# A change to a kernel

A Trainium2 kernel in raw Bass. Each change is traced through the code before it is run; then its result is given, and at the end why.

## The inputs

From the reference program:

~~~python
D_MODEL = 1024
BATCH = 1
SEQ = 512
DEPTH = 1
HEAD_DIM = 128
MIX_WIDTH = D_MODEL
GDN_WIDTH = MIX_WIDTH // 2
RET_WIDTH = MIX_WIDTH - GDN_WIDTH
GDN_HEADS = GDN_WIDTH // HEAD_DIM
RET_HEADS = RET_WIDTH // HEAD_DIM
SHORT_CONV = 4
FFN_CONV = 3
D_FF = ((8 * D_MODEL // 3 + 255) // 256) * 256
CHUNK = 64
RET_ROPE_BASE = 10000.0
EPS = 1e-6
IN_SPLITS = (GDN_WIDTH, GDN_WIDTH, GDN_WIDTH, GDN_WIDTH, GDN_HEADS, GDN_HEADS,
             RET_WIDTH, RET_WIDTH, RET_WIDTH, RET_WIDTH)
IN_COLS = 4 * GDN_WIDTH + 2 * GDN_HEADS + 4 * RET_WIDTH
DEPTH_2 = 2
HEAD_DIM_2 = 64
Q_HEADS = 8
KV_HEADS = 2
GROUP = Q_HEADS // KV_HEADS
ATTN_WIDTH = Q_HEADS * HEAD_DIM_2
KV_WIDTH = KV_HEADS * HEAD_DIM_2
WINDOW = 128
BLOCK = 128
POOL_WIDTH = D_MODEL - ATTN_WIDTH
POOL_WINDOWS = (2, 4, 8, 16)
POOL_GROUPS = len(POOL_WINDOWS)
POOL_GC = POOL_WIDTH // POOL_GROUPS
EVEN_IN = ATTN_WIDTH + 2 * KV_WIDTH + ATTN_WIDTH + POOL_WIDTH + POOL_WIDTH
CONV_WIDTH = D_MODEL
CONV_K = 31
def setup_inputs(seed=0):
    out = dict(first_inputs(seed))
    for name, value in second_inputs(seed + 1).items():
        if name != "x":
            out[name + "_2"] = value
    return out
def setup_inputs(seed=0):
    import zlib
    import numpy as np
    out = dict(_drawn_inputs(seed))
    spreads = {}
    factors = {'gdn_norm_w': 4.504, 'mlp_norm_w': 2.939, 'a_sinks_2': 3.802, 'c_ln_b_2': 4.766}
    for name, (base, spread) in spreads.items():
        noise = np.random.default_rng([zlib.crc32(name.encode()), seed]).standard_normal(out[name].shape)
        drawn = base * np.exp(spread * noise) if base else spread * noise
        out[name] = __import__('jax').numpy.asarray(drawn.astype(out[name].dtype))
    for name, factor in factors.items():
        out[name] = (out[name] * factor).astype(out[name].dtype)
    return out
~~~

## The kernel

This version passes the check below. Parts that the changes do not touch are left out, as marked.

~~~python
import math
from contextlib import ExitStack
import numpy as np
import concourse.bass as bass
from concourse import mybir
P = 128
S = 512
D = 1024
KT = D // P
NB = S // P
H = 4
GW = H * P
IN_COLS = 8 * GW + 2 * H
DFF = 2816
FT = DFF // P
EPS = 1e-6
EVEN_IN = 2304
QH = 8
HD2 = 64
CK = 31
NEG = -1e30
F32 = mybir.dt.float32
F32R = mybir.dt.float32r
ACT = mybir.ActivationFunctionType
ALU = mybir.AluOpType
AX = mybir.AxisListType
MUL, ADD, SUB = ALU.mult, ALU.add, ALU.subtract
VECS = [("attn_norm_w", 8), ("mlp_norm_w", 8), ("final_norm_w", 8), ("pre0", 8), ("pre1", 8),
        ("post0", 8), ("post1", 8), ("pool_scale", 4), ("dw_b", 8), ("ln_g", 8), ("ln_b", 8),
        ("gdn_norm_w", 1)]
VEC_AT, _n = {}, 0
for _name, _rows in VECS:
    VEC_AT[_name] = _n
    _n += _rows
NVEC = _n
U1, U2, U3, U4, U5, U6, U7, U8 = 0, 32, 40, 84, 108, 126, 134, 158
UNITS = 166
# ... lines 38 to 44 stand in the diff
WIDE = (12, U8, U8 + 4)
def unit_half(n):
    for q in QUADS:
        if 0 <= n - 2 * q < 8:
            return q + (n - 2 * q) % 4, (n - 2 * q) // 4
    return n // 2, n % 2
def halves_when_done(u):
    for q in QUADS:
        if 0 <= u - q < 4:
            return 2 * q + 5 + u - q
    for q in WIDE:
        if 0 <= u - q < 4:
            return 2 * q + 8
    return 2 * u + 2
def wide(u):
    return any(0 <= u - q < 4 for q in WIDE)
def split_when_free(p):
    return 4 * p - 2 if 2 * (p - 2) in QUADS else 4 * (p - 1)
def loads_before(p):
    n = 0
    for q in range(p % 2, p + 1, 2):
        n += 3 if U6 <= 2 * q < U7 else 2
# ... lines 67 to 69 left out
def build(nc, a, const, out):
    ctx = ExitStack()
    with ctx:
# ... lines 73 to 81 left out
        AR = 65536
        G = 204800
        IDENT = at("ident", [P, P], F32, G)
        ONES = at("ones", [P, P], F32, G + 512)
# ... lines 86 to 93 left out
        KQ = at("kq", [P, H, 2, S], F32, AR)
# ... lines 95 to 98 left out
        GT = at("gates", [P, 8, S], F32, AR + 32768)
        M = at("m", [P, NB * H, P], F32, AR + 32768)
# ... lines 101 to 108 left out
        RR = at("rr", [P, H, S], F32, AR + 73728)
# ... lines 110 to 145 left out
        ACTS = at("mlp_act", [P, FT, 2, S], F32R, AR + 49152)
# ... lines 147 to 176 left out
        DG = at("tap_diag", [P, sum(PE_TAPS), P], F32, AR + 16384)
# ... lines 178 to 182 left out
        PS = ctx.enter_context(nc.psum_tensor("ps", [P, 8, S], F32))
        MX = PS[:, 4:8, :]
# ... lines 185 to 187 left out
        bank_free = sem("bank_free")
        op_src, op_hi, op_lo = sem("op_src"), sem("op_hi"), sem("op_lo")
        sq_ready, acc_done = sem("sq_ready"), sem("acc_done")
        stat_filled, rstd_ready = sem("stat_filled"), sem("rstd_ready")
        dchain, achain, gchain = sem("dve_step"), sem("act_step"), sem("pool_step")
# ... lines 193 to 206 left out
        g_filled, m_ready, qk_filled = sem("g_filled"), sem("m_ready"), sem("qk_filled")
# ... lines 208 to 214 left out
        rsq_ready, rssq_filled, rr_ready = sem("ret_sq"), sem("ret_ssq_filled"), sem("ret_rstd")
        tok_filled, tokv_ready, tokk_ready = sem("tok_filled"), sem("tok_v_ready"), sem("tok_k_ready")
# ... lines 217 to 219 left out
        so_filled, o_ready, s_ready = sem("so_filled"), sem("gdn_o_ready"), sem("state_ready")
        gate_done = sem("gate_silu")
# ... lines 222 to 227 left out
        ff_prod, ff_hi, ff_lo = sem("ff_product"), sem("ff_hi"), sem("ff_lo")
# ... lines 229 to 245 left out
        def _(sp):
# ... lines 247 to 326 left out
            for p in range(U5 // 2, U6 // 2):
                free_slot(p)
                j = p - U5 // 2
# ... lines 330 to 337 left out
                if j == 0:
                    sp.wait_ge(half_done, 2 * U5)
# ... lines 340 to 346 left out
            for p in range(U6 // 2, U7 // 2):
                free_slot(p)
                c0 = (p - U6 // 2) * 256
# ... lines 350 to 355 left out
            for p in range(U7 // 2, U7 // 2 + 8):
                free_slot(p)
                j = p - U7 // 2
                pair(p, p % 2, w7, (j // 2) * 256 + (j % 2) * D)
                if j == 2:
                    sp.wait_ge(op_src, 40)
                    sp.dma_start(WPOST[:, :], a["post_norm_2"][1:2, :].broadcast_to([P, D])) \
                        .then_inc(wpost_in, 16)
            for p in range(U7 // 2 + 8, U8 // 2):
                free_slot(p)
                pair(p, p % 2, w7, 2 * D + (p - U7 // 2 - 8) * 256)
# ... lines 367 to 377 left out
        def half_k(n):
            u = unit_half(n)[0]
            return 3 if U4 <= u < U5 and ((u - U4) // 2) % 3 == 2 else 4
        def by_heads(n):
            u = unit_half(n)[0]
            return U5 <= u < U5 + 4 or U5 + 6 <= u < U5 + 10
# ... lines 384 to 397 left out
        def _(gp):
# ... lines 399 to 408 left out
            nc.gpsimd.memset(ONES[:, :], 1.0).then_inc(ones_ready, 1)
# ... lines 410 to 425 left out
            gp.wait_ge(m_ready, 1)
# ... lines 427 to 440 left out
            for u in range(U4, UNITS):
                unit(u)
                k = u - U7 - 2
                if 0 <= k < KT:
                    if k == 0:
                        gp.wait_ge(half_done, 2 * U7)
                        gp.wait_ge(par_ready, 4)
                    n0, n1 = sum(PE_TAPS[:k]), sum(PE_TAPS[:k + 1])
# ... lines 449 to 451 left out
                                            .broadcast_to([P, n1 - n0, P]), MUL).then_inc(diag_ready, 1)
        @block.scalar
        def _(act):
            steps = [0]
            def step(ins):
                steps[0] += 1
                ins.then_inc(achain, 1)
                act.wait_ge(achain, steps[0])
            def split_hi(n, i=None):
                p = unit_half(n)[0] // 2
                if n >= UNITS * 2:
                    return
                if i is None:
                    act.wait_ge(raw_in[p % 2], 16 * loads_before(p))
                    if n >= 4:
                        act.wait_ge(half_done, n - 3)
                else:
                    act.wait_ge(raw_in[p % 2], i * 32 + 16 * loads_before(p))
                    act.wait_ge(half_done, i * 8 + n - 3)
                nc.scalar.activation(ring_half(WH, n), raw_half(n), ACT.Copy).then_inc(w_hi, 1)
# ... lines 472 to 480 stand in the diff
                if k >= 2:
                    if st == 6:
                        act.wait_ge(ln_added, k - 1)
                    else:
                        act.wait_ge(acc_done, 8 * acc_round(st) + k - 1)
                nc.scalar.activation(dst, src, ACT.Square).then_inc(sq_ready, 1)
            def stat(st):
                if st == 6:
                    act.wait_ge(ln_added, KT)
                else:
                    act.wait_ge(stat_filled, acc_round(st) + 1)
                step(nc.scalar.activation(RSTD[:, :], PS[:, 6 if st == 6 else 7, :], ACT.Ln,
                                          bias=CB[:, 0:1], scale=1.0 / D))
                nc.scalar.activation(RSTD[:, :], RSTD[:, :], ACT.Exp, scale=-0.5).then_inc(rstd_ready, 1)
            act.wait_ge(par_ready, 1)
            act.wait_ge(ones_ready, 5)
            for k in range(KT):
                act.wait_ge(op_src, k + 1)
                operand_hi(SC[:, k % 2, :], XA[:, k, 0, :], vec("attn_norm_w", k))
                square(0, k, SC[:, k % 2, :], SC[:, 2 + k % 2, :])
                if k % 2 == 1 and k < 7:
                    split_hi(k // 2)
            def tile_silu(u):
                act.wait_ge(conv_ready, u + 1)
                d = KQ[:, u % 4, u // 4, :] if u < 8 else V[:, u - 8, :]
                nc.scalar.activation(d, d, ACT.Silu).then_inc(silu_done, 1)
            def values(c):
                act.wait_ge(tok_filled, 2 * c + 2)
                for h in range(H):
                    nc.scalar.activation(VB[:, h, :], PS[:, 5, h * P:(h + 1) * P], ACT.Copy,
                                         scale=BETA[:, 4 * c + h:4 * c + h + 1]).then_inc(tokv_ready, 1)
# ... lines 512 to 515 left out
            def outputs(c):
                act.wait_ge(so_filled, 2 * c + 1)
                nc.scalar.activation(KQ[:, :, 1, c * P:(c + 1) * P],
                                     PS[:, 6, :].rearrange("p (h i) -> p h i", h=H), ACT.Copy) \
                    .then_inc(o_ready, 1)
# ... lines 521 to 528 left out
            def ret_norm(r):
                act.wait_ge(rssq_filled, r + 1)
                rr = RR[:, 2 * r:2 * r + 2, :]
                step(nc.scalar.activation(rr, MX[:, 0:2, :], ACT.Ln, bias=CB[:, 0:1], scale=1.0 / P))
                nc.scalar.activation(rr, rr, ACT.Exp, scale=-0.5).then_inc(rr_ready, 1)
            for u in range(U1, U2):
# ... lines 535 to 539 left out
                if u == 12:
                    act.wait_ge(silu_done, 8)
                    nc.scalar.activation(SQ4[:, :, :], KQ[:, :, 0, :], ACT.Square).then_inc(sqk, 1)
# ... lines 543 to 550 left out
                    nc.scalar.activation(SQ4[:, :, :], KQ[:, :, 1, :], ACT.Square).then_inc(sqk, 1)
# ... lines 552 to 557 left out
                if u == 14:
# ... lines 559 to 566 left out
                    nc.scalar.activation(M[:, :, :], M[:, :, :], ACT.Exp, scale=-1.0).then_inc(dexp, 1)
# ... lines 568 to 575 left out
                if u == 25:
                    act.wait_ge(ro_ready, 4)
                    nc.scalar.activation(RR[:, :, :], RV[:, :, :, :].rearrange("p h b i -> p h (b i)"),
                                         ACT.Square).then_inc(rsq_ready, 1)
                    ret_norm(0)
                if u == 26:
                    new_values(0)
                    values(1)
                    outputs(0)
                if u == 27:
                    weights_t(1)
                    ret_norm(1)
                if u == 28:
                    new_values(1)
                    values(2)
                    outputs(1)
                if u == 29:
                    act.wait_ge(bank_free, M1 + 28)
                    nc.scalar.activation(GT[:, 0:4, :], GT[:, 0:4, :], ACT.Silu).then_inc(gate_done, 1)
                    weights_t(2)
                if u == 30:
                    new_values(2)
                    values(3)
                    outputs(2)
                if u == 31:
# ... lines 601 to 618 stand in the diff
            def from_residual(k):
                act.wait_ge(bank_free, M2 + k + 1)
                operand_hi(RES[:, k, :], XB[:, k, 0, :], vec("mlp_norm_w", k))
                square(1, k, RES[:, k, :], SQ2[:, k % 2, :])
            for u in range(U2, U3):
                k = u - U2
                splits(u)
                act.wait_ge(xt_filled, 8 + k + 1)
                if k >= 2:
                    act.wait_ge(bank_free, M2 + k - 1)
                nc.scalar.activation(XT2[:, k % 2, :], PS[:, 4 + k % 4, :], ACT.Copy).then_inc(xt_taken, 1)
                if k >= 1:
                    from_residual(k - 1)
            from_residual(KT - 1)
            stat(1)
            with act.Fori(0, 11) as i:
                for j in range(4):
                    split_hi(2 * (U3 + j) + 3, i)
                    split_hi(2 * (U3 + j) + 4, i)
                    if j < 2:
                        act.wait_ge(ff_conv, i * 2 + j + 1)
                        nc.scalar.activation(CF[:, j, :], CF[:, j, :], ACT.Silu).then_inc(ff_silu, 1)
                    else:
                        act.wait_ge(ff_prod, i * 2 + j - 1)
                        nc.scalar.activation(ACTS[:, bass.ds(i * 2 + (j - 2), 1), 0, :]
                                             .rearrange("p a s -> p (a s)"), PRODF[:, j - 2, :], ACT.Copy) \
                            .then_inc(ff_hi, 1)
            for u in range(U4, U5 + 1):
                if u > U4 and (u - U4) % 6 == 0:
                    for k in (2 * ((u - U4) // 6) - 2, 2 * ((u - U4) // 6) - 1):
                        act.wait_ge(bank_free, M4 + k + 1)
# ... lines 650 to 658 stand in the diff
            def probs(j):
                act.wait_ge(sc_ready, j + 1)
                lo = P if j < 2 else 0
                for t in range(4):
                    nc.scalar.activation(SB[:, j % 2, t, lo:256], SB[:, j % 2, t, lo:256], ACT.Exp,
                                         bias=AS[:, 1, t:t + 1], accum_out=AS[:, 2, t:t + 1]) \
                        .then_inc(p_exp, 1)
                nc.scalar.activation(AS[:, 3, 0:4], AS[:, 3, 0:4], ACT.Exp).then_inc(p_exp, 1)
            for u in range(U5, U6):
                splits(u)
                if u == U5:
                    stat(3)
                j = u - (U5 + 6)
                if j == 0:
                    act.wait_ge(vt_filled, 1)
                    nc.scalar.activation(VS[:, :, :], PS[:, 7, :].rearrange("p (b d) -> p b d", b=NB),
                                         ACT.Copy).then_inc(vt_ready, 1)
                if 1 <= j <= 8:
                    act.wait_ge(pt_filled, j)
                    lo = 1 if j - 1 < 2 else 0
# ... lines 679 to 681 left out
                if 0 <= j < 8:
                    probs(j)
                if 1 <= j <= 8:
                    b, kv = (j - 1) // 2, (j - 1) % 2
                    act.wait_ge(ov_filled, j)
                    nc.scalar.activation(MIXF[kv * HD2:(kv + 1) * HD2, 0:4, b * P:(b + 1) * P],
                                         PS[kv * HD2:(kv + 1) * HD2, 6, :]
                                         .rearrange("p (t i) -> p t i", t=4), ACT.Copy).then_inc(ov_taken, 1)
                if j == 9:
                    act.wait_ge(py_filled, 1)
                    for g in range(4):
                        nc.scalar.activation(PL[:, g, :], MX[:, g, :], ACT.Copy,
                                             scale=vec("pool_scale", g)).then_inc(py_taken, 1)
                    act.wait_ge(bank_free, M5 + 10)
                    nc.scalar.activation(GA[:, :, :], GA[:, :, :], ACT.Silu).then_inc(gate_done, 1)
                if j == 10:
                    for t in range(4):
                        act.wait_ge(op_src, 24 + t + 1)
                        operand_hi(MIXF[:, t, :], XB[:, t, 0, :], 1.0)
                if j >= 9:
# ... lines 702 to 724 stand in the diff
            stat(5)
            for u in range(U7, U8):
                splits(u)
                j = u - U7
                if j < 16 and j % 4 >= 2:
                    act.wait_ge(bank_free, M7 + j + 1)
                    nc.scalar.activation(ABUF[:, j % 4, :], ABUF[:, j % 4, :], ACT.Sigmoid) \
                        .then_inc(sig_done, 1)
            split_hi(2 * U8 + 3)
            for k in range(KT):
                act.wait_ge(bank_free, M7 + 16 + k + 1)
                nc.scalar.activation(GT3[:, k, :], GT3[:, k, :], ACT.Silu).then_inc(gate_done, 1)
            for k in range(KT):
                act.wait_ge(cm_taken, k + 1)
                square(6, k, CV[:, k, :], CT[:, k % 2, :])
            stat(6)
            for k in range(KT + 1):
                if k < KT:
                    act.wait_ge(ln_in, k + 1)
                    nc.scalar.activation(CV[:, k, :], CV[:, k, :], ACT.Silu, bias=vec("ln_b", k)) \
                        .then_inc(ln_done, 1)
                if k >= 1:
                    act.wait_ge(op_src, 40 + k)
                    operand_hi(CV[:, k - 1, :], XB[:, k - 1, 0, :], 1.0)
                if k >= 2:
                    split_hi(2 * U8 + k + 2)
# ... lines 751 to 755 left out
            def squares_by_token(g):
                for b in range(NB):
# ... lines 758 to 763 left out
                    nc.scalar.activation(CT[:, b % 2, :], PS[:, (M8 + b) % 4, :], ACT.Square,
# ... lines 765 to 767 left out
            split_hi(2 * U8 + 11)
            squares_by_token(0)
            for k in range(4):
                split_hi(2 * U8 + 12 + k)
# ... lines 772 to 777 left out
        def _(dve):
# ... lines 779 to 799 left out
            MX16 = MX.rearrange("p b (h i) -> p (b h) i", h=H)
# ... lines 801 to 810 left out
            for k in range(KT + 1):
                if k < KT:
# ... lines 813 to 815 left out
                    v.tensor_copy(SC[:, k % 2, :], PS[:, 4 + k % 4, :]).then_inc(op_src, 1)
                if k >= 1:
                    q = k - 1
                    dve.wait_ge(op_src, q + 1)
                    operand_lo(q, SC[:, q % 2, :], XA[:, q, 1, :], XA[:, q, 0, :], vec("attn_norm_w", q))
                    accumulate(0, q, SC[:, 2 + q % 2, :])
            def conv_tile(u):
                t = {0: 4, 1: 0, 2: 8}[u // 4] + u % 4
                d = KQ[:, u % 4, u // 4, :] if u < 8 else V[:, u - 8, :]
                x = PAD[:, u % 2, :]
                v.tensor_tensor(x[:, 3:3 + S], PS[:, u % 4, :], RSTD[:, :], MUL).then_inc(bank_free, 1)
                dve.wait_ge(bank_free, u + 1)
# ... lines 828 to 834 left out
            def rotate_tile(u):
# ... lines 836 to 840 left out
                v.stream_shuffle(SC[:, u % 2, :], PS[:, u % 4, :], SWAP).then_inc(bank_free, 1)
                dve.wait_ge(bank_free, u + 1)
# ... lines 843 to 869 left out
            def keys(c):
# ... lines 871 to 876 left out
                v.tensor_tensor(KD[:, :, :], kt, KDC[:, 4 * c:4 * c + 4].unsqueeze(2)
                                .broadcast_to([P, H, P]), MUL).then_inc(tokk_ready, 1)
                if c > 0:
                    v.tensor_tensor(QD[:, :, :], KQ[:, :, 1, c * P:(c + 1) * P],
# ... lines 881 to 892 left out
            for u in range(U1, U2):
# ... lines 894 to 907 left out
                if u == 12:
# ... lines 909 to 914 left out
                                                op0=MUL, op1=MUL))
                    step(v.tensor_scalar(SPB, SPB, 1.0, None, ADD))
                    v.reciprocal(BETA, SPB).then_inc(gb_ready, 1)
                    v.tensor_tensor(T[:, :, :], UPPER.unsqueeze(1).broadcast_to([P, 16, P]), lastdim(GG), MUL) \
                        .then_inc(gu_ready, 1)
                    dve.wait_ge(r4_ready, 1)
                    v.tensor_tensor(KQ[:, :, 0, :], KQ[:, :, 0, :], R4[:, :, :], MUL).then_inc(kq_normed, 1)
                if u == 13:
                    dve.wait_ge(gc_filled, 1)
                    v.tensor_copy(GC, PS[:, 4, 0:16]).then_inc(gc_ready, 1)
                    dve.wait_ge(r4_ready, 2)
                    v.tensor_tensor(KQ[:, :, 1, :], KQ[:, :, 1, :], R4[:, :, :], MUL).then_inc(kq_normed, 1)
                if u == 14:
                    dve.wait_ge(eb_ready, 1)
                    step(v.scalar_tensor_tensor(out=BEN, in0=BETA, scalar=-1.0, in1=EGC, op0=MUL, op1=MUL))
                    dve.wait_ge(eb_ready, 2)
                    v.tensor_tensor(TT[:, :, :], MX16, lastdim(GC), SUB).then_inc(x1_ready, 1)
                    dve.wait_ge(x1_ready, 1)
                    v.tensor_scalar(T[:, :, :], TT[:, :, :], 0.0, None, ALU.min).then_inc(dmm_ready, 1)
                    v.tensor_scalar(M[:, :, :], TT[:, :, :], 0.0, None, ALU.max).then_inc(dmm_ready, 1)
# ... lines 935 to 943 stand in the diff
                    dve.wait_ge(qk_filled, 1)
                    v.tensor_tensor(QKT[:, :, :], MX16, T[:, :, :], MUL).then_inc(qkt_ready, 1)
                    dve.wait_ge(qkt_ready, 1)
                    dve.wait_ge(m_ready, 1)
                    step(v.tensor_tensor(T[:, :, :], M[:, :, :], PAIRM.unsqueeze(1).broadcast_to([P, 16, P]), MUL))
                    v.scalar_tensor_tensor(out=T[:, :, :], in0=T[:, :, :], scalar=-1.0,
                                           in1=IDENT[:, :].unsqueeze(1).broadcast_to([P, 16, P]),
                                           op0=MUL, op1=ADD).then_inc(t2_ready, 1)
                if 18 <= u <= 23:
                    level(u - 18)
                if u in RET_GAP:
                    ret_scores(RET_GAP.index(u))
                if u in (24, 26, 28, 30):
                    keys((u - 24) // 2)
                if not 12 <= u < 15:
                    tile_done(u)
                if u == 0:
                    dve.wait_ge(rstd_ready, 1)
                if u < 12:
                    conv_tile(u)
                elif u < 15:
                    pass
                elif u == 15:
                    dve.wait_ge(rcol_ready, 1)
# ... lines 968 to 973 stand in the diff
                    v.tensor_tensor(GT[:, u - 24, :], PS[:, u % 4, :], RSTD[:, :], MUL).then_inc(bank_free, 1)
                if u == 1:
                    dve.wait_ge(c2_in, 96)
                    v.tensor_copy(ABH[:, :, :], ABR[:, :, :]).then_inc(ab_split, 1)
                    dve.wait_ge(ab_split, 1)
                    v.tensor_tensor(ABL[:, :, :], ABR[:, :, :], f32(ABH[:, :, :]), SUB).then_inc(ab_split, 1)
                    v.tensor_tensor(CS[:, 0, :], CS[:, 0, :], RSTD[:, :], MUL)
                    step(v.tensor_tensor(CS[:, 1, :], CS[:, 1, :], RSTD[:, :], MUL))
                if u == 30:
                    dve.wait_ge(rr_ready, 2)
                    for h in range(H):
                        o = RV[:, h, :, :].rearrange("p b i -> p (b i)")
                        step(v.tensor_tensor(o, o, RR[:, h, :], MUL))
                        if h == 0:
                            dve.wait_ge(gate_done, 1)
                        v.tensor_tensor(o, o, GT[:, h, :], MUL).then_inc(op_src, 1)
            for h in range(H):
                operand_lo(8 + h, RV[:, h, :, :].rearrange("p b i -> p (b i)"), XA[:, h, 1, :], XA[:, h, 0, :])
            dve.wait_ge(rr_ready, 3)
            for h in range(H + 1):
                if h < H:
                    o = KQ[:, h, 1, :]
                    step(v.scalar_tensor_tensor(out=o, in0=o, scalar=vec("gdn_norm_w"), in1=RR[:, h, :],
                                                op0=MUL, op1=MUL))
                    if h == 0:
                        dve.wait_ge(gate_done, 2)
                    v.tensor_tensor(o, o, GT[:, 4 + h, :], MUL).then_inc(op_src, 1)
                if h >= 1:
                    operand_lo(12 + h - 1, KQ[:, h - 1, 1, :], XA[:, 3 + h, 1, :], XA[:, 3 + h, 0, :])
# ... lines 1003 to 1005 left out
            for k in range(KT):
                tile_done(U2 + k)
                dve.wait_ge(xt_taken, k + 1)
                v.tensor_tensor(RES[:, k, :], PS[:, (M2 + k) % 4, :], XT2[:, k % 2, :], ADD) \
                    .then_inc(bank_free, 1)
                if k >= 1:
                    after_residual(k - 1)
            dve.wait_ge(bank_free, M2 + KT)
# ... lines 1014 to 1019 left out
            with dve.Fori(0, 11) as i:
                late[0] = i * PER
                for j in range(4):
# ... lines 1023 to 1025 left out
                    t = i * 2 + (j % 2 + FT * (j // 2))
                    w = [MCW[:, q, bass.ds(t, 1)] for q in range(3)]
                    v.tensor_tensor(x[:, 3:3 + S], PS[:, j, :], RSTD[:, :], MUL).then_inc(bank_free, 1)
                    dve.wait_ge(bank_free, i * 4 + (M3 + j + 1))
# ... lines 1030 to 1040 left out
                for j in range(2):
                    dve.wait_ge(ff_hi, i * 2 + (j + 1))
                    act_hi, act_lo = (ACTS[:, bass.ds(i * 2 + j, 1), q, :].rearrange("p a s -> p (a s)")
                                      for q in range(2))
                    v.tensor_tensor(act_lo, PRODF[:, j, :], f32(act_hi), SUB).then_inc(ff_lo, 1)
# ... lines 1046 to 1048 left out
            for k in range(KT):
                tile_done(U4 + 6 * (k // 2) + 4 + k % 2)
                v.tensor_tensor(RES[:, k, :], PS[:, (M4 + k) % 4, :], RES[:, k, :], ADD).then_inc(bank_free, 1)
# ... lines 1052 to 1055 left out
            for k in range(KT + 1):
                if k < KT:
                    v.scalar_tensor_tensor(out=RES[:, k, :], in0=RES[:, k, :], scalar=vec("final_norm_w", k),
                                           in1=RSTD[:, :], op0=MUL, op1=MUL).then_inc(op_src, 1)
                if k >= 1:
                    dve.wait_ge(op_src, 16 + k)
# ... lines 1062 to 1095 left out
            for u in range(U5, U6):
                n = u - U5
# ... lines 1098 to 1106 left out
                v.tensor_tensor(dst, bank, RSTD[:, :], MUL).then_inc(bank_free, 1)
                if 10 <= n < 14:
                    dve.wait_ge(bank_free, M5 + n + 1)
                    pool(n - 10)
                if n == 16:
                    dve.wait_ge(ov_taken, 8)
                    dve.wait_ge(gate_done, 3)
                    for t in range(4):
                        v.tensor_tensor(MIXF[:, t, :], MIXF[:, t, :], GA[:, t, :], MUL).then_inc(op_src, 1)
# ... lines 1116 to 1118 left out
            for g in range(5):
                if g < 4:
                    dve.wait_ge(gate_done, 4 + g)
                    v.tensor_tensor(MIXF[:, 4 + g, :], PL[:, g, :], GB[:, g, :], MUL).then_inc(op_src, 1)
                if g >= 1:
                    operand_lo(36 + g - 1, MIXF[:, 3 + g, :], XB[:, 3 + g, 1, :], XB[:, 3 + g, 0, :])
            def post(st, name, f, yt):
                dve.wait_ge(rstd_ready, st + 1)
                for k in range(KT + 1):
                    if k < KT:
                        step(v.scalar_tensor_tensor(out=yt[:, k % 2, :], in0=Y[:, k, :], scalar=vec(name, k),
                                                    in1=RSTD[:, :], op0=MUL, op1=MUL))
                        v.tensor_tensor(RES[:, k, :], RES[:, k, :], yt[:, k % 2, :], ADD).then_inc(op_src, 1)
                    if k >= 1:
                        q = k - 1
                        dve.wait_ge(op_src, 32 + k)
                        operand_lo(f + q, RES[:, q, :], XA[:, q, 1, :], XA[:, q, 0, :], vec("pre1", q))
                        accumulate(5, q, SQ3[:, q % 2, :])
            for k in range(KT):
                tile_done(U6 + k)
                v.tensor_copy(Y[:, k, :], PS[:, (M6 + k) % 4, :]).then_inc(bank_free, 1)
# ... lines 1140 to 1145 left out
            todo = [(k, i) for k in range(KT) for i in range(CK - PE_TAPS[k] + 1)]
            def taps(n, tiles):
                for _ in range(n):
# ... lines 1149 to 1156 left out
                    elif i < CK - PE_TAPS[k]:
# ... lines 1158 to 1163 left out
            for u in range(U7, U8):
                n = u - U7
# ... lines 1166 to 1170 left out
                if n < 16 and n % 4 >= 2:
                    v.tensor_tensor(dst, bank, RSTD[:, :], MUL).then_inc(bank_free, 1)
                    dve.wait_ge(bank_free, M7 + n + 1)
# ... lines 1174 to 1177 left out
                else:
                    v.tensor_tensor(dst, bank, RSTD[:, :], MUL).then_inc(bank_free, 1)
# ... lines 1180 to 1190 left out
            dve.wait_ge(gate_done, 16 - 1)
            for k in range(KT + 2):
# ... lines 1193 to 1195 left out
                if 1 <= k <= KT:
                    dve.wait_ge(ln_done, k)
                    v.tensor_tensor(CV[:, k - 1, :], CV[:, k - 1, :], GT3[:, k - 1, :], MUL) \
                        .then_inc(op_src, 1)
# ... lines 1200 to 1202 left out
            for g in range(2):
                for b in range(NB):
                    dve.wait_ge(ysq_done, 4 * g + b + 1)
                    v.tensor_tensor(YTOK[:, b, g * 512:(g + 1) * 512], PS[:, (M8 + b) % 4, :],
                                    WPOST[:, g * 512:(g + 1) * 512], MUL).then_inc(bank_free, 1)
# ... lines 1208 to 1211 left out
            dve.wait_ge(bank_free, M8 + 8)
# ... lines 1213 to 1216 left out
                    v.scalar_tensor_tensor(out=y, in0=y, scalar=AS[:, 3, b:b + 1],
                                           in1=REST[:, b, g * 512:(g + 1) * 512],
                                           op0=MUL, op1=ADD).then_inc(ot_ready, 1)
        @block.tensor
        def _(pe):
            mm, tr = nc.tensor.matmul, nc.tensor.transpose
            def operand(f):
                pe.wait_ge(op_hi, f + 1)
                pe.wait_ge(op_lo, f + 1)
            def three(out, w_hi_, w_lo_, x_hi_, x_lo_, first, last):
                mm(out, w_hi_, x_hi_, start=first, stop=False)
                mm(out, w_hi_, x_lo_, start=False, stop=False)
                return mm(out, w_lo_, x_hi_, start=False, stop=last)
            def half_unit(n, out, X, k0, kn, first, last, fill=None, later=None):
                for s_ in (w_hi, w_lo):
                    pe.wait_ge(s_, n + 1 if later is None else later + (n + 1))
                for k in range(kn):
                    if fill is not None:
                        operand(8 * fill + k0 + k)
                    ins = three(out, WH[:, n % 4, k, :], WL[:, n % 4, k, :],
# ... lines 1237 to 1242 stand in the diff
                        if u == q:
                            for j in range(4):
# ... lines 1245 to 1250 stand in the diff
                                  fill if u == q else None)
                        return
                if m >= 4:
                    pe.wait_ge(bank_free, m - 3 if mlater is None else mlater + (m - 3))
                out = PS[:, m % 4, :]
                half_unit(2 * u, out, X, 0, 4, True, False, fill, later)
                half_unit(2 * u + 1, out, X, 4, 4, False, True, fill, later)
            def wide_half(n, X, fill=None, last_of=None):
                q0 = max(q for q in WIDE if q <= n // 2)
                k = n - 2 * q0
                m = q0 if q0 < U2 else M8 + q0 - U8
                for s_ in (w_hi, w_lo):
                    pe.wait_ge(s_, n + 1)
                if fill is not None:
                    operand(8 * fill + k)
                w, wl = (r[:, n % 4, :, :].rearrange("p t c -> p (t c)") for r in (WH, WL))
                for b in range(NB):
                    if k == 0:
                        pe.wait_ge(bank_free, m + b - 3)
                    xh, xl = (X[:, k, q, b * P:(b + 1) * P] for q in range(2))
# ... lines 1271 to 1274 left out
            def stat(st):
                pe.wait_ge(acc_done, 8 * (acc_round(st) + 1))
                mm(PS[:, 7, :], ONES[:, :], ACC[:, :], start=True, stop=True).then_inc(stat_filled, 1)
            def rstd_columns(n):
                pe.wait_ge(rstd_ready, n)
                for b in range(NB):
                    ins = mm(PS[:, 6, b:b + 1], RSTD[0:1, b * P:(b + 1) * P], ONES[0:1, 0:1],
# ... lines 1282 to 1293 left out
            for k in range(KT):
                if k >= 4:
                    pe.wait_ge(op_src, k - 3)
# ... lines 1297 to 1300 left out
            def ret_head(h):
# ... lines 1302 to 1307 left out
                def score(jb):
                    if 4 * h + jb >= 2:
                        pe.wait_ge(rs_ready, 4 * h + jb - 1)
                    mm(PS[:, 4 + jb % 2, 0:S - jb * P], RK[:, h % 2, jb * P:(jb + 1) * P],
                       RQ[:, h % 2, jb * P:], start=True, stop=True).then_inc(rs_filled, 1)
                def value(jb):
                    pe.wait_ge(rs_ready, 4 * h + jb + 1)
                    ins = mm(PS[:, 6, jb * P:], RV[:, h, jb, :], RS[:, jb % 2, 0:S - jb * P],
# ... lines 1316 to 1323 left out
            def level(l):
# ... lines 1325 to 1327 left out
                for c in range(NB):
# ... lines 1329 to 1333 left out
                    for h in range(H):
                        a_ = 4 * c + h
                        ins = mm(PS[:, 4 + c, h * 64:(h + 1) * 64], M[:, a_, :], half(TT[:, a_, :], 1),
                                 start=True, stop=True)
                    ins.then_inc(xp_filled, 1)
                for c in range(NB):
                    pe.wait_ge(xs_ready, 4 * l + c + 1)
                    pe.wait_ge(xz_ready, 4 * l + c + 1)
                    for h in range(H):
                        a_ = 4 * c + h
                        ins = mm(PS[:, 4 + c, 256 + h * 64:256 + (h + 1) * 64], T[:, a_, :],
                                 half(XZ[:, c, h, :], 1), start=True, stop=True)
                        if l < 5:
                            ins = mm(PS[:, 4 + c, h * 64:(h + 1) * 64], XZ[:, c, h, :],
                                     half(T[:, a_, :], 0), start=True, stop=True)
                    ins.then_inc(txp_filled, 1)
            def by_token(c):
                if c >= 1:
                    pe.wait_ge(tokk_ready, c)
                    pe.wait_ge(tokv_ready, 4 * c)
                for j, bank in ((0, 4), (1, 5)):
                    for h in range(H):
                        src = KQ[:, h, 0, c * P:(c + 1) * P] if j == 0 else V[:, h, c * P:(c + 1) * P]
                        ins = tr(PS[:, bank, h * P:(h + 1) * P], src, IDENT[:, :])
                    ins.then_inc(tok_filled, 1)
            def weights_t(c):
                pe.wait_ge(tokk_ready, c + 1)
                pe.wait_ge(o_ready, c)
                for h in range(H):
                    ins = mm(PS[:, 6, h * P:(h + 1) * P], KB[:, h, :], TT[:, 4 * c + h, :], start=True, stop=True)
                ins.then_inc(nw_filled, 1)
            def new_values(c):
                pe.wait_ge(tokv_ready, 4 * (c + 1))
# ... lines 1367 to 1369 left out
                for h in range(H):
                    o = PS[:, 7, h * P:(h + 1) * P]
                    ins = mm(o, TT[:, 4 * c + h, :], VB[:, h, :], start=True, stop=(c == 0))
                    if c >= 1:
                        ins = mm(o, NW[:, h, :], ST8[:, h, :], start=False, stop=True)
                ins.then_inc(u_filled, 1)
            def out_and_state(c):
# ... lines 1377 to 1382 left out
                for h in range(H):
                    o = PS[:, 6, h * P:(h + 1) * P]
                    ins = mm(o, UU[:, h, :], QKT[:, 4 * c + h, :], start=True, stop=(c == 0))
                    if c >= 1:
                        ins = mm(o, ST8[:, h, :], QD[:, h, :], start=False, stop=True)
                ins.then_inc(so_filled, 1)
                if c < NB - 1:
                    if c == 0:
                        pe.wait_ge(tokk_ready, 1)
                    for h in range(H):
                        ins = mm(PS[:, 7, h * P:(h + 1) * P], KD[:, h, :], UU[:, h, :], start=True, stop=True)
                    ins.then_inc(so_filled, 1)
            def ret_ssq(r):
                pe.wait_ge(rsq_ready, 1)
                pe.wait_ge(tokk_ready, r + 1)
                pe.wait_ge(tokv_ready, 4 * (r + 1))
                for h in range(2):
                    ins = mm(PS[:, 4 + h, :], ONES[:, :], RR[:, 2 * r + h, :], start=True, stop=True)
                ins.then_inc(rssq_filled, 1)
            for u in range(U1, U2):
# ... lines 1403 to 1422 left out
                if u == 12 or u == 13:
# ... lines 1424 to 1426 left out
                    if u == 13:
                        pe.wait_ge(r4_ready, 1)
                        pe.wait_ge(gu_ready, 1)
                        mm(PS[:, 4, 0:16], UPPER, GG, start=True, stop=True).then_inc(gc_filled, 1)
                    for h in (1, 2, 3, 0):
                        if h == 0 and u == 13:
                            pe.wait_ge(gc_ready, 1)
                        ins = mm(PS[:, 4 + h, :], ONES[:, :], SQ4[:, h, :], start=True, stop=True)
                    ins.then_inc(ssq_filled, 1)
                if u == 14:
                    pe.wait_ge(r4_ready, 2)
                    for c in range(NB):
                        ins = mm(PS[:, 4 + c, :], ONES[:, :],
                                 T[:, 4 * c:4 * c + 4, :].rearrange("p h i -> p (h i)"), start=True, stop=True)
                    ins.then_inc(gcb_filled, 1)
                if u == 15 or u == 16:
# ... lines 1443 to 1445 left out
                    else:
                        pe.wait_ge(m_ready, 1)
                    for c in range(NB):
                        for h in range(H):
                            ins = mm(PS[:, 4 + c, h * P:(h + 1) * P], KQ[:, h, 0, c * P:(c + 1) * P],
                                     KQ[:, h, u - 15, c * P:(c + 1) * P], start=True, stop=True)
                    ins.then_inc(g_filled if u == 15 else qk_filled, 1)
# ... lines 1453 to 1472 left out
                if u == 26:
                    new_values(0)
                    pe.wait_ge(rr_ready, 1)
                    by_token(1)
                    out_and_state(0)
                if u == 27:
                    weights_t(1)
                    ret_ssq(1)
                if u == 28:
                    new_values(1)
                    pe.wait_ge(rr_ready, 2)
                    by_token(2)
                    out_and_state(1)
                if u == 29:
                    weights_t(2)
                if u == 30:
                    new_values(2)
                    by_token(3)
                    out_and_state(2)
                if u == 31:
# ... lines 1493 to 1505 stand in the diff
                    pe.wait_ge(x2_in, 16 * NB)
                    pe.wait_ge(rr_ready, 3)
                if k >= 4:
                    pe.wait_ge(xt_taken, k - 3)
                for b in range(NB):
                    ins = tr(PS[:, 4 + k % 4, b * P:(b + 1) * P], XTOK2[:, b, k * P:(k + 1) * P], IDENT[:, :])
                ins.then_inc(xt_filled, 1)
            pe.wait_ge(xt_taken, KT)
            stat(1)
            operand(23)
# ... lines 1516 to 1529 stand in the diff
                                  g == 0 and hf == 0, g == 2 and hf == 1, later=i * 24)
            stat(2)
            def probs_t(j):
                pe.wait_ge(p_ready, j + 1)
                if j >= 1:
                    pe.wait_ge(ov_taken, j)
                else:
                    pe.wait_ge(vt_ready, 1)
                for t in range(4):
                    for w in range(1 if j < 2 else 0, 2):
                        ins = tr(PS[:, 6 + t // 2, (2 * (t % 2) + w) * P:(2 * (t % 2) + w + 1) * P],
                                 SB[:, j % 2, t, w * P:(w + 1) * P], IDENT[:, :])
                ins.then_inc(pt_filled, 1)
            def scores(j):
                b, kv = j // 2, j % 2
                r = slice(kv * HD2, (kv + 1) * HD2)
                if j >= 1:
                    pe.wait_ge(sc_ready, j)
                for t in range(4):
                    lo = 0 if b else P
                    ins = mm(PS[:, 4 + t // 2, (t % 2) * 256 + lo:(t % 2 + 1) * 256],
# ... lines 1551 to 1553 left out
            def values(j):
# ... lines 1555 to 1557 left out
                for w in range(0 if b else 1, 2):
                    ins = mm(PS[r, 6, :], VS[:, b - 1 + w, r], PTS[:, :, w, :],
                             start=(w == (0 if b else 1)), stop=(w == 1))
                ins.then_inc(ov_filled, 1)
            for u in range(U5, U6):
                n = u - U5
                unit(u, M5 + n, XA, fill=3 if n == 0 else None, midway=3)
                j = n - 6
                if j == 0:
                    pe.wait_ge(bank_free, M5 + 6)
# ... lines 1568 to 1577 left out
                if j == 9:
# ... lines 1579 to 1581 left out
                    for g in range(4):
                        ins = mm(PS[:, 4 + g, :], PW[:, g, :], PL[:, g, :], start=True, stop=True)
                    ins.then_inc(py_filled, 1)
            for k in range(KT):
                unit(U6 + k, M6 + k, XB, fill=4 if k == 0 else None)
            pe.wait_ge(py_taken, 4)
            stat(4)
            def conv_part(k):
# ... lines 1590 to 1595 left out
                n = PE_TAPS[k]
                for t in range(n):
                    i = CK - n + t
                    ins = mm(PS[:, 4 + k % 3, :], DG[:, sum(PE_TAPS[:k]) + t, :], GLU[:, k, i:i + S],
# ... lines 1600 to 1603 left out
            for n in range(24):
                unit(U7 + n, M7 + n, XA, fill=5 if n == 0 else None, midway=5)
# ... lines 1606 to 1608 left out
            for k in range(KT):
                pe.wait_ge(cv_ready, k + 1)
                ins = mm(PS[:, 7, :], ONES[:, :], CV[:, k, :], start=(k == 0), stop=(k == KT - 1))
            ins.then_inc(cm_filled, 1)
            for k in range(KT):
                pe.wait_ge(sq_ready, 48 + k + 1)
                ins = mm(PS[:, 6, :], ONES[:, :], CT[:, k % 2, :], start=(k == 0), stop=(k == KT - 1))
# ... lines 1616 to 1681 left out
~~~

## The check

Each version is built for the chip and then run in the instruction-level simulator with its race detector on. The run must end, and the outputs must be finite and agree with the reference within bounds. A version can fail by a data race, a semaphore race, a deadlock, NaN or inf, wrong values, a read of memory that it has not written, or a refusal by the build. The simulator fills memory that was never written with NaN and refuses most reads of bytes that still belong to an earlier tile.

## Change 1, to the kernel above

~~~diff
--- before.py
+++ after.py
@@ -38,7 +38,7 @@
 M1, M2, M3, M4, M5, M6, M7, M8 = 0, 32, 40, 84, 92, 110, 118, 142
 PAIRS = UNITS // 2
 FILL = {1: 0, 2: 1, 3: 2, 5: 3, 6: 4, 7: 5, 8: 6}
-PE_TAPS = [6, 6, 6, 6, 6, 6, 8, 8]
+PE_TAPS = [6, 6, 7, 7, 7, 7, 8, 8]
 REST_BANK = [4, 5, 7, 6]
 RET_GAP = [19, 20, 23, 24]
 QUADS = (U2, U5, U6, U7)
@@ -472,9 +472,8 @@
             def splits(u):
                 if u not in QUADS:
                     split_hi(2 * u + 3)
-                split_hi(2 * u + 4)
-            def split_early(u):
-                split_hi(2 * u + 3)
+                if u not in QUADS and u + 1 not in QUADS:
+                    split_hi(2 * u + 4)
             def operand_hi(src, dst, scale):
                 nc.scalar.activation(dst, src, ACT.Copy, scale=scale).then_inc(op_hi, 1)
             def square(st, k, src, dst):
@@ -601,18 +600,21 @@
                     weights_t(3)
                     new_values(3)
                     outputs(3)
+                    act.wait_ge(o_ready, 4)
+                    act.wait_ge(op_src, 12)
+                    nc.scalar.activation(RR[:, :, :], KQ[:, :, 1, :], ACT.Square).then_inc(rsq_ready, 1)
+                    act.wait_ge(bank_free, M1 + 32)
+                    nc.scalar.activation(GT[:, 4:8, :], GT[:, 4:8, :], ACT.Silu).then_inc(gate_done, 1)
             act.wait_ge(half_done, 2 * U2)
-            split_early(U2)
             for h in range(H):
                 act.wait_ge(op_src, 8 + h + 1)
                 operand_hi(RV[:, h, :, :].rearrange("p b i -> p (b i)"), XA[:, h, 0, :], 1.0)
-            act.wait_ge(o_ready, 4)
-            nc.scalar.activation(RR[:, :, :], KQ[:, :, 1, :], ACT.Square).then_inc(rsq_ready, 1)
+            split_hi(2 * U2 + 2)
+            split_hi(2 * U2 + 3)
             act.wait_ge(rssq_filled, 3)
             step(nc.scalar.activation(RR[:, :, :], MX, ACT.Ln, bias=CB[:, 0:1], scale=1.0 / P))
             nc.scalar.activation(RR[:, :, :], RR[:, :, :], ACT.Exp, scale=-0.5).then_inc(rr_ready, 1)
-            act.wait_ge(bank_free, M1 + 32)
-            nc.scalar.activation(GT[:, 4:8, :], GT[:, 4:8, :], ACT.Silu).then_inc(gate_done, 1)
+            split_hi(2 * U2 + 4)
             for h in range(H):
                 act.wait_ge(op_src, 12 + h + 1)
                 operand_hi(KQ[:, h, 1, :], XA[:, 4 + h, 0, :], 1.0)
@@ -650,9 +652,13 @@
                         square(2, k, RES[:, k, :], SQ4B[:, k % 2, :])
                 if u < U5:
                     splits(u)
-            split_early(U5)
             stat(2)
+            split_hi(2 * U5 + 2)
             for k in range(KT):
+                if k == 4:
+                    split_hi(2 * U5 + 3)
+                if k == 7:
+                    split_hi(2 * U5 + 4)
                 act.wait_ge(op_src, 16 + k + 1)
                 operand_hi(RES[:, k, :], XA[:, k, 0, :], vec("pre0", k))
                 square(3, k, RES[:, k, :], SQ3[:, k % 2, :])
@@ -702,23 +708,29 @@
                     g = j - 9
                     act.wait_ge(bank_free, M5 + 14 + g + 1)
                     nc.scalar.activation(GB[:, g, :], GB[:, g, :], ACT.Silu).then_inc(gate_done, 1)
-            split_early(U6)
+            split_hi(2 * U6 + 2)
+            split_hi(2 * U6 + 3)
             act.wait_ge(bank_free, M5 + 18)
             nc.scalar.activation(GB[:, 3, :], GB[:, 3, :], ACT.Silu).then_inc(gate_done, 1)
             for g in range(4):
                 act.wait_ge(op_src, 28 + g + 1)
                 operand_hi(MIXF[:, 4 + g, :], XB[:, 4 + g, 0, :], 1.0)
+            split_hi(2 * U6 + 4)
             for u in range(U6, U7):
                 splits(u)
                 k = u - U6
                 if k >= 1:
                     act.wait_ge(bank_free, M6 + k)
                     square(4, k - 1, Y[:, k - 1, :], SQ3[:, (k - 1) % 2, :])
-            split_early(U7)
             act.wait_ge(bank_free, M6 + KT)
             square(4, KT - 1, Y[:, KT - 1, :], SQ3[:, 1, :])
             stat(4)
+            split_hi(2 * U7 + 2)
             for k in range(KT):
+                if k == 4:
+                    split_hi(2 * U7 + 3)
+                if k == 7:
+                    split_hi(2 * U7 + 4)
                 act.wait_ge(op_src, 32 + k + 1)
                 operand_hi(RES[:, k, :], XA[:, k, 0, :], vec("pre1", k))
                 square(5, k, RES[:, k, :], SQ3[:, k % 2, :])
@@ -935,9 +947,6 @@
                     dve.wait_ge(lb_ready, 1)
                     dve.wait_ge(dexp, 2)
                     step(v.tensor_tensor(M[:, :, :], M[:, :, :], LB[:, :, :], MUL))
-                if u == 15:
-                    dve.wait_ge(g_filled, 1)
-                    v.tensor_tensor(M[:, :, :], MX16, M[:, :, :], MUL).then_inc(m_ready, 1)
                 if u == 16:
                     dve.wait_ge(dt_ready, 1)
                     v.tensor_copy(KDC.unsqueeze(2), T[:, :, P - 1:P])
@@ -968,6 +977,8 @@
                     for b in range(NB):
                         v.tensor_scalar(RV[:, :, b, :], PS[:, b, :].rearrange("p (h d) -> p h d", h=H),
                                         RCOL[:, b:b + 1], None, MUL).then_inc(bank_free, 1)
+                    dve.wait_ge(g_filled, 1)
+                    v.tensor_tensor(M[:, :, :], MX16, M[:, :, :], MUL).then_inc(m_ready, 1)
                 elif u < 24:
                     rotate_tile(u)
                 else:
@@ -1237,6 +1248,14 @@
                                 X[:, k0 + k, 0, :], X[:, k0 + k, 1, :],
                                 first and k == 0, last and k == kn - 1)
                 ins.then_inc(half_done, 1)
+            def deltanet_ssq():
+                pe.wait_ge(rsq_ready, 2)
+                pe.wait_ge(tokk_ready, 4)
+                pe.wait_ge(tokv_ready, 16)
+                pe.wait_ge(o_ready, 4)
+                for h in range(H):
+                    ins = mm(PS[:, 4 + h, :], ONES[:, :], RR[:, h, :], start=True, stop=True)
+                ins.then_inc(rssq_filled, 1)
             def unit(u, m, X, fill=None, later=None, mlater=None, midway=None):
                 for q in QUADS:
                     if 0 <= u - q < 4:
@@ -1245,6 +1264,8 @@
                                 pe.wait_ge(bank_free, m + j - 3)
                                 half_unit(2 * q + j, PS[:, (m + j) % 4, :], X, 0, 4, True, False,
                                           fill if j == 0 else None)
+                                if j == 1 and u == U2:
+                                    deltanet_ssq()
                             if midway is not None:
                                 stat(midway)
                         half_unit(2 * q + 4 + u - q, PS[:, m % 4, :], X, 4, 4, False, True,
@@ -1493,13 +1514,6 @@
                     weights_t(3)
                     new_values(3)
                     out_and_state(3)
-            pe.wait_ge(rsq_ready, 2)
-            pe.wait_ge(tokk_ready, 4)
-            pe.wait_ge(tokv_ready, 16)
-            pe.wait_ge(o_ready, 4)
-            for h in range(H):
-                ins = mm(PS[:, 4 + h, :], ONES[:, :], RR[:, h, :], start=True, stop=True)
-            ins.then_inc(rssq_filled, 1)
             for k in range(KT):
                 unit(U2 + k, M2 + k, XA, fill=1 if k == 0 else None)
                 if k == 0:
@@ -1516,14 +1530,17 @@
             with pe.Fori(0, 11) as i:
                 for j in range(4):
                     unit(U3 + j, M3 + j, XB, later=i * 8, mlater=i * 4)
-            pe.wait_ge(ff_hi, FT)
-            pe.wait_ge(ff_lo, FT)
+            pe.wait_ge(ff_hi, 16)
+            pe.wait_ge(ff_lo, 16)
             with pe.Fori(0, 2) as i:
                 for j in range(12):
                     g, t, o = j // 2 % 3, j % 2, j // 6
                     m = M4 + 2 * o + t
                     if g == 0:
                         pe.wait_ge(bank_free, i * 4 + (m - 3))
+                    if g == 2:
+                        pe.wait_ge(ff_hi, FT)
+                        pe.wait_ge(ff_lo, FT)
                     kn = 4 if g < 2 else 3
                     for hf in range(2):
                         half_unit(2 * (U4 + j) + hf, PS[:, m % 4, :], ACTS, 8 * g + kn * hf, kn,
~~~

### Trace

1. The hunks, in order.
- `PE_TAPS`: 52 taps become 56. This sizes `DG` and touches `todo` and `conv_part`.
- `splits`: skips `2u+4` for a QUADS unit and for the unit before one; `split_early` goes.
- ACT, u == 31 and after: the `RR` Square and the `GT[:, 4:8]` Silu move into u == 31; halves 66, 67 and 68 are split by hand.
- ACT around U5, U6, U7: the same hand splitting.
- DVE u == 15: the `M` multiply moves behind the `RV` copies.
- PE: the DeltaNet sum of squares (banks 4 to 7) moves behind half 65.
- PE down projection: the waits for 22 become 16, and 22 moves to `g == 2`.

2. Is any half split twice, skipped, or out of order, given that `w_hi` is a count? QUADS = 32, 108, 126, 134.
- U2: `splits(30)` gives 63, 64; `splits(31)` gives 65; by hand 66, 67, 68; `splits(32)` none; `splits(33)` gives 69, 70.
- U5: `splits(107)` gives 217, then 218, 219 (k = 4), 220 (k = 7), then `splits(109)` gives 221.
- U6: 253, then 254, 255, 256, then 257.
- U7: 269, then 270, 271, 272, then 273.
- A middle case, `splits(50)`-like units away from QUADS, is unchanged; U8 still gets 317, 318, 319.

Every index appears once, in order. No call of `split_early` remains in the printed lines.

3. U2: can ACT and PE wait on each other? ACT at u == 31 waits `o_ready` 4 (its own, from `outputs(3)`), `op_src` 12 (DVE at u == 30, which needs `rr_ready` 2 and `gate_done` 1, both given by ACT earlier), then `bank_free` 32 (DVE at u == 31 after half 63, whose split 63 is old). Then `half_done` 64, four `operand_hi`, and splits 66 (needs `half_done` 63) and 67 (needs 64). PE half 64 needs `w_hi` 65 and half 65 needs 66; both splits exist. Their operands are f = 8 to 11, whose `operand_hi` calls come before ACT waits `rssq_filled` 3. `deltanet_ssq` comes after half 65 and needs `rsq_ready` 2, already raised. Split 68 needs `half_done` 65. Half 68 needs operands 12 to 15, which follow `rr_ready` 3. The chain moves forward throughout.

4. Does the earlier Square overwrite `RR` under a reader? DVE reads `RR[:, h, :]` in a `step`, before the product that raises `op_src`; value 12 covers head 3. PE's read in `ret_ssq(1)` ended before `rssq_filled` 2, which `ret_norm(1)` waited for. Its input `KQ[:, :, 1, :]` is written by ACT itself, and the ACT wait on `o_ready` 4 closes that read. The Trainium skill warns that a same-engine read after write needs a semaphore; that wait is one.

5. The Silu on `GT[:, 4:8]`: u = 28 to 31 write these tiles, and `bank_free` 32 counts the last. DVE at u == 30 reads only `GT[:, 0:4]`. The order of `gate_done` 1 and 2 stays, both from ACT, so DVE's `gate_done` 2 still means this Silu.

6. Banks of `deltanet_ssq`. Halves 64 to 67 go to banks (32+j) % 4 = 0 to 3; the sums go to 4 to 7. Banks 4 and 5 were read by tok consumers (`tokk_ready` 4, `tokv_ready` 16), bank 6 by `outputs(3)` (`o_ready` 4); bank 7 held `new_values(3)`, read before `out_and_state(3)` could fill bank 6. The four waits moved along with the block. The next writer of bank 4 is the transpose at k == 0, after `rr_ready` 3. ScalarE's read of MX precedes that, so no collision of the kind the Trainium skill describes for one bank and quadrant occurs.

7. U5: split 218 now follows `stat(2)`. PE's `stat(2)` needs only M4 work; half 216 needs splits 216 and 217, both done, plus f = 24 to 27. At k == 4 split 219 needs `half_done` 216, true already. At k == 7 split 220 needs 217, that is half 216, whose four operands come from k = 0 to 3. DVE's `operand_lo` for them waits at most for squares already issued. Halves 218 and 219 then run, and `stat(3)` midway follows; ACT reaches its `stat(3)` after 220. SP's wait `half_done` 2*U5 = 216 precedes pair 55, which split 218 reads; half 215 is finished by then.

8. U6: splits 254 and 255 need halves 250 and 251; 256 needs half 252, whose operands 32 to 35 come from j == 10. U7 repeats U5 with 270, 271, 272; pair 68 waits for 268 splits, met by `splits(132)`. Pair 69 waits 4*69-2 = 274, that is through split 273, which needs only pair 67. Closed.

9. DVE u == 15: `tile_done(15)` waits `half_done` 2*12+8 = 32, then `rcol_ready`, four `RV` copies, then `g_filled`. Could `m_ready` be needed for half 31? GpSimd has `gp.wait_ge(m_ready, 1)` among left-out lines, as does PE's order of wide halves against the u == 15 scores. In the printed lines PE needs `m_ready` only at u == 16, after its unit 15, and ACT's split 31 is from `splits(14)`. The copies touch banks 0 to 3, the product banks 4 to 7. `M *= LB` is a `step`, so the product reads finished data. No printed cycle exists; the position of the GpSimd wait is unprinted.

10. Down projection. j = 0, 1 have g = 0 (tiles 0 to 7); j = 2, 3 have g = 1 (tiles 8 to 15); j = 4, 5 have g = 2 (tiles 16 to 21). With 16 raised in order by one engine each, tiles 0 to 15 are in; `g == 2` waits 22. Both trips and o = 1 pass that wait. ACT's last trip splits up to 2*43+4+80 = 170, needing `half_done` 167, which the up projection supplies, so ACT reaches product 22 without PE. Banks: m = 84 waits `bank_free` 81, the release of unit 80 in bank 0.

11. `PE_TAPS`: `DG` starts at AR+16384 and grows from 26624 to 28672 bytes, ending at AR+45056 instead of AR+43008. Printed arena offsets of AR+32768 (`GT`, `M`) and AR+49152 (`ACTS`) belong to earlier phases. Buffers of the conv phase and the body of `taps` are left out, so nothing printed overlaps. GpSimd, PE and DVE all derive counts from the list: tile 2 has PE taps i = 24 to 30, DVE i < 24, and the entry i = 24 in `todo` is the merge. All 31 taps occur once; `diag_ready` still rises once per tile.

12. Weighing: no certain fault was met. The riskiest new access is the early Square into `RR`, closed by `act.wait_ge(op_src, 12)`. What stays open is the 2048 bytes `DG` gained and the unprinted GpSimd order around `m_ready`. The forecast is a pass.

Verdict before the run: it passes the check (chance of passing: 80 in 100).

### Result

The version passed the check.

## Why change 1 passed

A near version failed with a data race:

~~~text
RaceCondition: Single-core race (core 0)
WRITE(rr_78) without proper synchronization with prior op READ(rr_78) which is DVE instruction #267, but this WRITE is only synchronized with DVE instructions through #265.
Prior Instruction I-2996 : DVE TensorTensor wait:S[ret_rstd]>=2 out=[dt.float32@ret_v_66_set:[[2048, 128], [1, 512]]] in=[dt.float32@ret_v_66_set:[[2048, 128], [1, 512]], dt.float32@rr_78_set:[[2048, 128], [1, 512]]] op=AluOpType.mult  update:S[dve_step]++1
[cut]
~~~

From that version to this one:

~~~diff
--- before.py
+++ after.py
@@ -602,4 +602,5 @@
                     outputs(3)
                     act.wait_ge(o_ready, 4)
+                    act.wait_ge(op_src, 12)
                     nc.scalar.activation(RR[:, :, :], KQ[:, :, 1, :], ACT.Square).then_inc(rsq_ready, 1)
                     act.wait_ge(bank_free, M1 + 32)
~~~

The place that could most easily break is `RR`, which the change lets ACT overwrite early. At u == 30 DVE runs `step(v.tensor_tensor(o, o, RR[:, h, :], MUL))` for four heads; once PE has finished, ACT's Square at u == 31 writes all of `RR[:, :, :]`. In the kernel before the change that Square stood after the loop over `act.wait_ge(op_src, 8 + h + 1)`, whose last trip waits for 12. The change moves it ahead of that loop, so the wait must be given again: `act.wait_ge(op_src, 12)`.

Count: 8 from the first tiles plus one per head gives 12. DVE raises the twelfth only after head 3's `step`, which waits for its own `RR` read to complete.

The near version lacks exactly that line. Its message names a write of `rr_78` against the DVE read that waits `ret_rstd` >= 2 and multiplies into `ret_v_66`, ordered only through DVE #265, while the read is #267. `act.wait_ge(o_ready, 4)` cannot help, because ACT itself raises `o_ready`. The rule comes from the message and the code: a write must be synchronised with the other engine's earlier read. The architecture page agrees that engines are ordered only by semaphores.

On a chip. No chip run of this version is shown, and a pass in the simulator leaves that open.

The trace in hindsight. The forecast was right. Step 4 decided it, with the correct line and count. Step 6 is unproven in "bank 7 held `new_values(3)`, read before `out_and_state(3)` could fill bank 6": the first matmul of `out_and_state` for `so_filled` reads `UU`, but the waits that would show this are left out. The claim is therefore a guess, not refuted. Step 8 is right in "Pair 69 waits 4*69-2 = 274, that is through split 273": 2*(69-2) = 134 is in QUADS, so 274 is right, and a count of 274 covers splits 0 to 273. Step 7 is false in "half 216 needs splits 216 and 217": `half_unit` waits for a count of n + 1 = 217, which splits 0 to 216 give, and split 217 is needed only by half 217; both were done, so the conclusion stands. Steps 9 and 11 rested on left-out lines, the GpSimd order around `m_ready` and the buffers beside `DG`; the pass settles both for the simulator.

To carry over. When a write to a shared buffer is moved ahead of a loop of waits, check which of those waits ordered it behind another engine's last read, and whether it is restated with the right count.
